# A change to a kernel

A Trainium2 kernel in raw Bass. Each change is traced through the code before it is run; then its result is given, and at the end why.

## The inputs

From the reference program:

~~~python
D_MODEL = 1024
BATCH = 1
SEQ = 1024
DEPTH = 2
CTX_LEN = 256
GRID_W = 64
NORM_EPS = 1e-6
MLSTM_WIDTH = 512
MLSTM_HEADS = 4
MLSTM_HEAD_DIM = MLSTM_WIDTH // MLSTM_HEADS
MLSTM_CHUNK = 64
RWKV_WIDTH = 512
RWKV_HEAD_DIM = 64
RWKV_HEADS = RWKV_WIDTH // RWKV_HEAD_DIM
RWKV_DECAY_LORA = 64
RWKV_ICLR_LORA = 64
RWKV_LN_EPS = 64e-5
HGRN_WIDTH = 512
HGRN_HEADS = 4
HGRN_CHUNK = 32
HYENA_WIDTH = 512
HYENA_BANDS = 16
HYENA_POS_DIM = 1 + 2 * HYENA_BANDS
HYENA_FILTER_HIDDEN = 64
HYENA_SIN_FREQ = 1.0
HYENA_FAST_DECAY = 0.3
HYENA_SLOW_DECAY = 1.5
HYENA_TARGET = 1e-2
HYENA_MOD_SHIFT = 0.05
EVEN_SPLITS = (MLSTM_WIDTH,) * 5 + (4 * MLSTM_HEADS,) + (RWKV_WIDTH,) * 4 + (2 * RWKV_DECAY_LORA, 2 * RWKV_ICLR_LORA)
EVEN_IN = sum(EVEN_SPLITS)
ODD_SPLITS = (HGRN_WIDTH,) * 5 + (HYENA_WIDTH,) * 4
ODD_IN = sum(ODD_SPLITS)
MIX_WIDTH_EVEN = MLSTM_WIDTH + RWKV_WIDTH
MIX_WIDTH_ODD = HGRN_WIDTH + HYENA_WIDTH
kernel_name = 'hybrid_mlstm_rwkv7_hgrn2_hyena_dit'
~~~

The reference program's inputs, by name, type and shape:

~~~text
x: float32 [1, 1024, 1024]
c: float32 [1, 1024]
ctx: float32 [1, 256, 1024]
c_ctx: float32 [1024]
l0_norm_g: float32 [1024]
l0_mod_w: float32 [1024, 3072]
l0_mod_b: float32 [3072]
l0_w_in: float32 [1024, 4880]
l0_w_out: float32 [1024, 1024]
l0_mlstm_conv_w: float32 [3, 1024]
l0_mlstm_gate_b: float32 [16]
l0_mlstm_norm_g: float32 [512]
l0_rwkv_mu: float32 [3, 512]
l0_rwkv_w0: float32 [2, 512]
l0_rwkv_w_up: float32 [2, 64, 512]
l0_rwkv_a0: float32 [2, 512]
l0_rwkv_a_up: float32 [2, 64, 512]
l0_rwkv_k_k: float32 [512]
l0_rwkv_k_a: float32 [512]
l0_rwkv_r_k: float32 [8, 64]
l0_rwkv_ln_w: float32 [512]
l0_rwkv_ln_b: float32 [512]
hgrn_lower_bounds: float32 [2, 512]
l1_norm_g: float32 [1024]
l1_mod_w: float32 [1024, 3072]
l1_mod_b: float32 [3072]
l1_w_in: float32 [1024, 4608]
l1_w_out: float32 [1024, 1024]
l1_hgrn_norm_g: float32 [512]
l1_hyena_short_w: float32 [3, 1536]
l1_hyena_short_b: float32 [1536]
l1_hyena_w1: float32 [33, 64]
l1_hyena_b1: float32 [64]
l1_hyena_w2: float32 [64, 64]
l1_hyena_b2: float32 [64]
l1_hyena_w3: float32 [64, 1024]
l1_hyena_bias: float32 [512]
final_norm_g: float32 [1024]
~~~

## The kernel

This version passes the check below. Parts that the changes do not touch are left out, as marked.

~~~python
from contextlib import ExitStack
import numpy as np
import concourse.bass as bass
from concourse import mybir
F32 = mybir.dt.float32
U32 = mybir.dt.uint32
ALU = mybir.AluOpType
ACT = mybir.ActivationFunctionType
AX = mybir.AxisListType
P = 128
D = 1024
KT = D // P
CTX, LAT = 256, 1024
TOK = CTX + LAT
TILES = TOK // P
CTX_TILES = CTX // P
W = 512
WT = W // P
# ... lines 19 to 24 left out
R_HEADS, R_DIM, R_CHUNK = 8, 64, 64
# ... lines 26 to 57 left out
class Program:
# ... lines 59 to 68 left out
        self.psum = ctx.enter_context(nc.psum_tensor("psum", [P, 8, BANK], F32))
        self.consts = self.keep("consts", [P, N_CONSTS])
        self.params = self.keep("params", [P, N_PARAMS])
    def keep(self, name, shape, dtype=F32):
        return self.ctx.enter_context(self.nc.sbuf_tensor(name, shape, dtype))
# ... lines 74 to 86 left out
    def const(self, name, rows=P):
        at, width = CONSTS[name]
        return self.consts[0:rows, at:at + width]
    def param(self, name, i, rows=P):
        at = PARAMS[name][0] + i
        return self.params[0:rows, at:at + 1]
# ... lines 93 to 97 left out
        def _(sp):
            for dst, of in copies:
                sp.dma_start(dst, of).then_inc(copied, 16)
            sp.wait_ge(copied, 16 * len(copies))
def stage_modulated_norm(p, layer, x, gate_dram, hT):
# ... lines 103 to 116 left out
    squares_ready = p.semaphore("norm_squares_ready")
# ... lines 118 to 127 left out
    with ExitStack() as local:
# ... lines 129 to 138 left out
        with nc.Block() as block:
# ... lines 140 to 183 left out
            def _(act):
                nc.scalar.activation(
                    silu[:, :, :], p.params[:, at_c:at_c + 16].rearrange("p (r k) -> p k r", r=2), ACT.Silu).then_inc(silu_ready, 1)
                for i in range(TILES):
                    act.wait_ge(x_loaded[i % SLOTS], 16 * (i // SLOTS + 1))
                    if i:
                        act.wait_ge(squares_ready, i)
                    nc.scalar.activation(junk[:, :], xt[:, i % SLOTS, :], ACT.Square,
                                         accum_out=stat[:, i, 0:1]).then_inc(squares_ready, 1)
                    act.wait_ge(mean_ready, i + 1)
                    nc.scalar.activation(stat[:, i, 2:3], stat[:, i, 1:2], ACT.Sqrt).then_inc(root_ready, 1)
# ... lines 195 to 206 left out
            def _(dve):
                def norm(i):
                    dve.wait_ge(squares_ready, i + 1)
# ... lines 210 to 248 left out
def stage_project(p, name, hT, w_dram, jobs, finish={}, silu={}, store={}, loads=(), norm=None):
# ... lines 250 to 258 left out
    roots_ready = p.semaphore("project_roots_ready")
# ... lines 260 to 285 left out
    with ExitStack() as local:
        weight = local.enter_context(nc.sbuf_tensor(f"project_weight_{name}", [P, SLOTS, KT, W], F32))
        if norm is not None:
            assert not finish
            squares = local.enter_context(nc.sbuf_tensor(f"project_squares_{name}", [P, 2, W], F32))
            stat = local.enter_context(nc.sbuf_tensor(f"project_stat_{name}", [P, 4, TILES, WT], F32))
            by_head = lambda a: a.rearrange("p (h n) -> p h n", h=WT)
        with nc.Block() as block:
            @block.sync
            def _(sp):
                for b, (col, width, *_) in enumerate(jobs):
                    if b >= SLOTS:
                        sp.wait_ge(products_ready, ends[b - SLOTS])
                    src = (p.dram[col].rearrange("(k p) n -> p k n", p=P) if isinstance(col, str)
                           else w_view[:, :, col:col + width])
                    sp.dma_start(weight[:, b % SLOTS, :, 0:width], src).then_inc(weight_loaded[b % SLOTS], 16)
# ... lines 302 to 316 left out
            def _(act):
                if norm is not None:
                    act.wait_ge(means_ready, 1)
                    nc.scalar.activation(stat[:, 2], stat[:, 1], ACT.Sqrt).then_inc(roots_ready, 1)
# ... lines 321 to 341 left out
            def _(dve):
# ... lines 343 to 347 left out
                if norm is not None:
# ... lines 349 to 352 left out
                    dve.wait_ge(roots_ready, 1)
                    then(nc.vector.reciprocal(stat[:, 3], stat[:, 2]))
                    for t in range(TILES):
                        wide = stat[:, 3, t, :].unsqueeze(2).broadcast_to([P, WT, P])
                        nc.vector.tensor_tensor(by_head(norm[:, t, :]), by_head(norm[:, t, :]), wide, ALU.mult).then_inc(normed, 1)
# ... lines 358 to 364 left out
            def _(pool):
                for dst, of in loads:
                    nc.gpsimd.dma_start(dst, of).then_inc(side_loaded, 16)
                if norm is not None:
                    for b in range(2):
                        for t in range(TILES):
# ... lines 371 to 375 left out
                            nc.gpsimd.tensor_tensor(norm[:, t, :], norm[:, t, :], jobs[b][3][:, t, :], ALU.mult).then_inc(gated, 1)
# ... lines 377 to 389 left out
    before, here, after = taps
# ... lines 391 to 398 left out
def stage_gate_rows(p, gate_i, gate_f, rows, carry):
# ... lines 400 to 407 left out
    with ExitStack() as local:
# ... lines 409 to 415 left out
        with nc.Block() as block:
# ... lines 417 to 430 left out
            def _(dve):
# ... lines 432 to 440 left out
                nc.vector.tensor_scalar(gate_f[:, :], gate_f[:, :], p.param("gate_b_f", 0, R), None, ALU.add).then_inc(biased, 1)
# ... lines 442 to 472 left out
def stage_gate_columns(p, rows, carry, sel, cols, carry_wide):
# ... lines 474 to 479 left out
    with nc.Block() as block:
        @block.tensor
        def _(pe):
            for n, name in enumerate(kinds):
                for c in range(TILES):
                    last = nc.tensor.transpose(p.psum[:, n, c * R:(c + 1) * R], rows[name][:, c * P:(c + 1) * P],
                                               p.const("ident")[0:R, 0:R])
                last.then_inc(turned, 1)
            for r in range(2 * M_HEADS):
                last = nc.tensor.matmul(p.psum[:, 4, r * TILES:(r + 1) * TILES], sel[0:R, r * P:(r + 1) * P],
                                        carry[:, :], start=True, stop=True)
            last.then_inc(turned, 1)
        @block.vector
        def _(dve):
            for n in range(4):
                dve.wait_ge(turned, n + 1)
                nc.vector.tensor_copy(cols[:, n], p.psum[:, n, 0:TILES * R].rearrange("p (c r) -> p c r", r=R)).then_inc(copied, 1)
            dve.wait_ge(turned, 5)
            nc.vector.tensor_copy(carry_wide[:, :, :],
                                              p.psum[:, 4, 0:8 * TILES].rearrange("p (r c) -> p r c", c=TILES)).then_inc(copied, 1)
def stage_turn(p, kT, k_tok):
# ... lines 501 to 504 left out
    with nc.Block() as block:
        @block.tensor
        def _(pe):
            for i in range(TILES):
                if i >= 8:
                    pe.wait_ge(copied, i - 7)
                for h in range(WT):
                    last = nc.tensor.transpose(p.psum[:, i % 8, h * P:(h + 1) * P], kT[:, h, i * P:(i + 1) * P],
                                               p.const("ident"))
                last.then_inc(turned, 1)
        @block.scalar
        def _(act):
            for i in range(TILES):
                act.wait_ge(turned, i + 1)
                nc.scalar.copy(k_tok[:, i, :, :], p.psum[:, i % 8, :].rearrange("p (h n) -> p h n", h=WT)).then_inc(copied, 1)
# ... lines 520 to 523 left out
def stage_mlstm_scan(p, qT, kT, k_tok, v_aug, rows, cols, carry_wide, sel, caps, y):
    nc = p.nc
    H, C = M_HEADS, M_CHUNK
# ... lines 527 to 538 left out
    with ExitStack() as local:
# ... lines 540 to 544 left out
        keys = sb("keys", [P, 2, H, P])
        num = sb("num", [P, 2, H, P + 1])
        den = sb("den", [P, 2, 3, H])
        with nc.Block() as block:
            @block.tensor
            def _(pe):
# ... lines 551 to 562 left out
                for i, (d, c) in enumerate(steps):
# ... lines 564 to 588 left out
                    for h in range(H):
                        last = nc.tensor.matmul(p.psum[:, update[0] + h // 2, (h % 2) * (P + 1):(h % 2 + 1) * (P + 1)],
                                                keys[:, i % 2, h, :], v_aug[:, c, h, :], start=True, stop=True)
                    last.then_inc(sig["update_ready"], 1)
            @block.scalar
            def _(act):
                for i, (d, c) in enumerate(steps):
                    act.wait_ge(sig["capped"], H * (i + 1))
                    if i >= 2:
                        act.wait_ge(sig["inside_ready"], i - 1)
                    nc.scalar.activation(weight[:, i % 2], capped[:, i % 2], ACT.Exp).then_inc(sig["weights_exp"], 1)
            @block.gpsimd
            def _(pool):
                for i, (d, c) in enumerate(steps):
                    if i >= 2:
                        pool.wait_ge(sig["update_ready"], i - 1)
                    nc.gpsimd.tensor_tensor(
                        keys[:, i % 2], k_tok[:, c], col(3, c, d).unsqueeze(2).broadcast_to([P, H, P]), ALU.mult).then_inc(sig["keys_scaled"], 1)
# ... lines 607 to 662 left out
def stage_heads_rmsnorm(p, y, gate, gate_dram, tiles, heads_eps):
    nc = p.nc
    H = WT
    p.begin_stage()
    squares = p.semaphore("hn_squares")
    sums = p.semaphore("hn_sums")
    roots = p.semaphore("hn_roots")
    done = p.semaphore("hn_done")
    gate_loaded = p.semaphore("hn_gate_loaded")
    with ExitStack() as local:
        sq = local.enter_context(nc.sbuf_tensor(f"hn_squares_t{len(tiles)}", [P, 2, W], F32))
        st = local.enter_context(nc.sbuf_tensor(f"hn_stat{len(tiles)}", [P, TILES, 3, H], F32))
        with nc.Block() as block:
            @block.sync
            def _(sp):
                sp.dma_start(gate, gate_dram).then_inc(gate_loaded, 16)
            @block.scalar
            def _(act):
                for i, t in enumerate(tiles):
                    if i >= 2:
                        act.wait_ge(sums, 2 * i - 2)
                    nc.scalar.activation(sq[:, i % 2, :], y[:, t, :], ACT.Square).then_inc(squares, 1)
                for i, t in enumerate(tiles):
                    act.wait_ge(sums, 2 * i + 2)
                    nc.scalar.activation(st[:, i, 1, :], st[:, i, 1, :], ACT.Sqrt).then_inc(roots, 1)
            @block.gpsimd
            def _(pool):
                pool.wait_ge(gate_loaded, 16)
                for i, t in enumerate(tiles):
                    pool.wait_ge(squares, i + 1)
                    nc.gpsimd.tensor_tensor(y[:, t, :], y[:, t, :], gate[:, t, :], ALU.mult).then_inc(done, 1)
            @block.vector
            def _(dve):
                for i, t in enumerate(tiles):
                    dve.wait_ge(squares, i + 1)
# ... lines 698 to 700 left out
                for i, t in enumerate(tiles):
                    dve.wait_ge(roots, i + 1)
# ... lines 703 to 707 left out
def stage_turn_back(p, y, tiles, scale, shift, factor, mix, first, offset=0):
# ... lines 709 to 714 left out
    with ExitStack() as local:
        mixT = local.enter_context(nc.sbuf_tensor(f"back_mixT{first}_{len(tiles)}", [P, WT, TOK], F32))
        with nc.Block() as block:
            @block.tensor
            def _(pe):
                for i, t in enumerate(tiles):
                    if i >= 8:
                        pe.wait_ge(copied, WT * (i - 7))
                    for h in range(WT):
                        last = nc.tensor.transpose(p.psum[:, i % 8, h * P:(h + 1) * P], y[:, t, h * P:(h + 1) * P],
                                                   p.const("ident"))
                    last.then_inc(turned, 1)
            @block.scalar
            def _(act):
                for i, t in enumerate(tiles):
                    act.wait_ge(turned, i + 1)
                    for h in range(WT):
                        nc.scalar.activation(mixT[:, h, offset + t * P:offset + (t + 1) * P],
                                                         p.psum[:, i % 8, h * P:(h + 1) * P], ACT.Identity,
                                                         scale=scale(h), bias=shift(h) if shift else 0.0).then_inc(copied, 1)
            @block.gpsimd
            def _(pool):
                if factor is not None:
                    for i, t in enumerate(tiles):
                        pool.wait_ge(copied, WT * (i + 1))
                        out = mixT[:, :, t * P:(t + 1) * P]
                        nc.gpsimd.tensor_tensor(out, out, factor[:, :, t * P:(t + 1) * P], ALU.mult).then_inc(multiplied, 1)
            @block.sync
            def _(sp):
                sp.wait_ge(copied, WT * len(tiles))
                if factor is not None:
                    sp.wait_ge(multiplied, len(tiles))
                at = offset + tiles[0] * P
                sp.dma_start(mix[first:first + WT, :, at:TOK].rearrange("k p t -> p k t"), mixT[:, :, at:TOK]).then_inc(stored, 16)
                sp.wait_ge(stored, 16)
def mlstm_branch(p, free, hT, mix):
    nc = p.nc
    w_in = p.dram["l0_w_in"]
    with ExitStack() as outer:
        so = lambda name, shape: outer.enter_context(nc.sbuf_tensor(name, shape, F32))
        y = so("m_y", [P, TILES, W])
        with ExitStack() as inner:
# ... lines 757 to 764 left out
            with ExitStack() as gates:
                sg = lambda name, shape: gates.enter_context(nc.sbuf_tensor(name, shape, F32))
                gate_rows = sg("m_gates", [GATE_ROWS, 2, TOK])
                with ExitStack() as raws:
                    raw = raws.enter_context(nc.sbuf_tensor("m_raw", [P, WT, TOK], F32))
                    conv = lambda out, which: (lambda then, j: conv3(
                        nc, then, out[:, j, :], raw[:, j, :], [p.param("conv_w", 8 * tap + WT * which + j) for tap in range(3)]))
# ... lines 772 to 780 left out
                    def _(pool):
                        nc.gpsimd.memset(v_aug[:, :, :, P:P + 1], 1.0)
# ... lines 783 to 792 left out
        stage_project(p, "mo", hT, w_in, [
            (3 * W, W, ACT.Sigmoid, gate_o, True, (0, TILES)), (4 * W, W, ACT.Silu, gate_z, True, (0, TILES))], norm=y)
        stage_turn_back(p, y, range(TILES), lambda h: p.param("m_norm_g", h), None, None, mix, 0)
R_CHUNKS = TOK // R_CHUNK
R_PAIRS = R_HEADS // 2
# ... lines 798 to 805 left out
        before = (s < t) if d == 0 else (s > t)
# ... lines 807 to 816 left out
def const_spread():
    out = np.zeros((2 * TILES, TILES, P), np.float32)
    for i in range(TILES):
        for h in range(2):
            out[2 * i + h, i, R_DIM * h:R_DIM * (h + 1)] = 1
# ... lines 822 to 829 left out
        def _(dve):
            mu = p.params[:, at:at + 12]
            nc.vector.tensor_scalar(taps[:, 0, :], mu, 0.5, None, ALU.mult).then_inc(made, 1)
            nc.vector.tensor_scalar(taps[:, 1, :], mu, -1.0, 1.0, ALU.mult, ALU.add).then_inc(made, 1)
def token_shift(nc, raw, outs, taps, which):
    def finish(then, j):
        n = which * WT + j
        for i, (rows, out) in enumerate(outs):
            side, here = taps[rows, 0, n:n + 1], taps[rows, 1, n:n + 1]
            last = conv3(nc, then, out[:, j, :], raw[rows, j, :], [side, here, side])
            if i < len(outs) - 1:
                then(last)
        return last
    return finish
def lora_products(nc, p, up, down, d, j, bank):
    for n, (at, width) in enumerate(GROUPS):
# ... lines 846 to 852 stand in the diff
    lora_ready = p.semaphore("rp_lora_ready")
    lora_read = p.semaphore("rp_lora_read")
    logs_ready = p.semaphore("rp_logs_ready")
    exps_ready = p.semaphore("rp_exps_ready")
    squares_ready = p.semaphore("rp_squares_ready")
    norms_ready = p.semaphore("rp_norms_ready")
    roots_ready = p.semaphore("rp_roots_ready")
    inverse_ready = p.semaphore("rp_inverse_ready")
    inverse_turned = p.semaphore("rp_inverse_turned")
    inverse_copied = p.semaphore("rp_inverse_copied")
    inverse_spread = p.semaphore("rp_inverse_spread")
    spread_loaded = p.semaphore("rp_spread_loaded")
    raw_keys_ready = p.semaphore("rp_raw_keys_ready")
    pair_done = p.semaphore("rp_pair_done")
    r_loaded, kr_loaded = p.semaphores("rp_r_loaded", 2), p.semaphores("rp_kr_loaded", 2)
    kk_ready = p.semaphore("rp_kk_ready")
    kk_moved = p.semaphores("rp_kk_moved", 2)
    half_e = -float(np.exp(-0.5))
    with ExitStack() as local:
        sb = lambda name, shape: local.enter_context(nc.sbuf_tensor(f"rp_{name}{d}", shape, F32))
        log_w, rate, decay = sb("log_w", [P, TOK]), sb("rate", [P, TOK]), sb("decay", [P, TOK])
        kk_buffers, norm, grown = sb("kk", [P, 2, TOK]), sb("norm", [P, TOK]), sb("grown", [P, TOK])
        carry_on = sb("carry_on", [P, TOK])
        r_in, kr_in = sb("r_in", [P, 2, TOK]), sb("kr_in", [P, 2, TOK])
        if d == 0:
            norms, inverse_rows, spread = sb("norms", [P, 3, 2 * TILES]), sb("inverse_rows", [2 * TILES, P]), sb("spread", [2 * TILES, TOK])
        chunked = lambda a: a.rearrange("p (c t) -> p c t", t=R_CHUNK)
        order = slice(None) if d == 0 else slice(None, None, -1)
        first, last_of_chunk = (0, R_CHUNK - 1) if d == 0 else (R_CHUNK - 1, 0)
        with nc.Block() as block:
            @block.sync
            def _(sp):
                if d == 0:
                    sp.dma_start(spread[:, :], p.dram["const_spread"]).then_inc(spread_loaded, 16)
                for j in range(R_PAIRS):
                    if j >= 2:
                        sp.wait_ge(pair_done, j - 1)
                    sp.dma_start(r_in[:, j % 2, :], r_dram[j]).then_inc(r_loaded[j % 2], 16)
                    sp.dma_start(kr_in[:, j % 2, :], kr_dram[j]).then_inc(kr_loaded[j % 2], 16)
                    if d == 1:
                        sp.dma_start(kk_buffers[:, j % 2, :], kk_dram[j]).then_inc(kk_moved[j % 2], 16)
                if d == 0:
                    for j in range(R_PAIRS):
                        sp.wait_ge(kk_ready, j + 1)
                        sp.dma_start(kk_dram[j], kk_buffers[:, j % 2, :]).then_inc(kk_moved[j % 2], 16)
                    for slot in range(2):
# ... lines 899 to 904 stand in the diff
                    lora_products(nc, p, up[:, 0], down[:, 0], d, j, 0)
# ... lines 906 to 916 stand in the diff
                    pe.wait_ge(spread_loaded, 16)
                    pe.wait_ge(inverse_copied, j + 1)
                    for t in range(TILES):
# ... lines 920 to 937 stand in the diff
                    for n, (at, width) in enumerate(GROUPS):
                        nc.scalar.activation(rate[:, at:at + width], p.psum[:, 3 + n, 0:width], ACT.Sigmoid,
                                             bias=p.param("r_a0", WT * d + j)).then_inc(lora_read, 1)
                    if d == 0:
                        act.wait_ge(inverse_turned, j + 1)
                        nc.scalar.copy(inverse_rows[:, :], p.psum[0:2 * TILES, 7, 0:P]).then_inc(inverse_copied, 1)
                    act.wait_ge(logs_ready, j + 1)
                    nc.scalar.activation(log_w[:, :], log_w[:, :], ACT.Exp).then_inc(exps_ready, 1)
# ... lines 946 to 951 stand in the diff
                def then(instruction):
                    made[0] += 1
                    instruction.then_inc(chain, 1)
# ... lines 955 to 969 stand in the diff
                    dve.wait_ge(lora_read, 6 * (j + 1))
                    then(nc.vector.tensor_scalar(log_w[:, :], log_w[:, :], half_e, None, ALU.mult))
                    then(nc.vector.tensor_tensor_scan(decay[:, order], carry_on[:, order], log_w[:, order], 0.0, ALU.mult, ALU.add))
                    nc.vector.tensor_tensor(log_w[:, :], decay[:, :], log_w[:, :], ALU.subtract).then_inc(logs_ready, 1)
                    if d == 0:
# ... lines 975 to 980 stand in the diff
                    dve.wait_ge(exps_ready, 3 * (j + 1))
                    for q in range(2):
                        rows = slice(R_DIM * q, R_DIM * q + R_DIM)
                        nc.vector.tensor_tensor(queries[rows, j, :, q, :], chunked(kk[rows, :]), chunked(log_w[rows, :]), ALU.mult)
                        nc.vector.tensor_tensor(queries[rows, j, :, 1 - q, :], chunked(grown[rows, :]), chunked(rT[rows, :]), ALU.mult)
                    then(nc.vector.tensor_copy(chunk_decay[:, j, :], chunked(grown[:, :])[:, :, last_of_chunk]))
                    then(nc.vector.tensor_tensor(norm[:, :], kk, rate[:, :], ALU.mult))
                    for q in range(2):
                        rows = slice(R_DIM * q, R_DIM * q + R_DIM)
                        last = nc.vector.scalar_tensor_tensor(keys[rows, j, :, q, :], chunked(norm[rows, :]), -1.0, chunked(decay[rows, :]),
                                                              ALU.mult, ALU.mult)
                    then(last)
                    then(nc.vector.tensor_scalar(rate[:, :], rate[:, :], p.param("r_k_a", j), mix_k[:, j:j + 1], ALU.mult, ALU.add))
                    then(nc.vector.tensor_tensor(rate[:, :], rate[:, :], krT, ALU.mult))
                    for q in range(2):
                        rows = slice(R_DIM * q, R_DIM * q + R_DIM)
                        last = nc.vector.tensor_tensor(keys[rows, j, :, 1 - q, :], chunked(rate[rows, :]), chunked(decay[rows, :]), ALU.mult)
                    last.then_inc(pair_done, 1)
                    dve.wait_ge(pair_done, j + 1)
def stage_rwkv_scan(p, d, queries, keys, vT, chunk_decay, y):
    nc = p.nc
    C, J = R_CHUNK, R_PAIRS
# ... lines 1003 to 1015 left out
    with ExitStack() as local:
# ... lines 1017 to 1037 left out
        with nc.Block() as block:
            @block.sync
            def _(sp):
                sp.dma_start(own[:, :], p.dram["const_rwkv"][:, d * R_MASKS:(d + 1) * R_MASKS]).then_inc(masks_loaded, 16)
            @block.tensor
            def _(pe):
                for i in range(0, N, 2):
                    def turn(lane, what, turned):
                        for j in range(J):
                            last = nc.tensor.transpose(bank(lane, 3)[:, j * P:(j + 1) * P], what(j, steps[i + lane]), p.const("ident"))
                        last.then_inc(turned, 1)
                    def between_levels(n):
                        for lane in range(2):
                            s = i + lane
                            if n == 0:
                                turn(lane, lambda j, c: keys[:, j, c, :, :].rearrange("p k t -> p (k t)"), sig["keys_turned"])
# ... lines 1054 to 1056 left out
                            elif n == 2:
                                pe.wait_ge(sig["v_copied"], s + 1)
                                turn(lane, lambda j, c: queries[:, j, c, :, :].rearrange("p k t -> p (k t)"), sig["queries_turned"])
# ... lines 1060 to 1066 left out
                    for lane in range(2):
# ... lines 1068 to 1071 left out
                        for j, q in both:
                            nc.tensor.matmul(bank(lane, q)[:, j * P:(j + 1) * P], keys[part(q), j, c, :, :],
                                             queries[part(q), j, c, :, :], start=True, stop=True)
                        for j, q in both:
                            last = nc.tensor.matmul(bank(lane, 2)[part(q), j * C:(j + 1) * C], queries[part(q), j, c, q, :],
                                                    keys[part(q), j, c, q, :], start=True, stop=True)
# ... lines 1078 to 1106 left out
                    for lane in range(2):
# ... lines 1108 to 1115 left out
                        for j, q in both:
                            nc.tensor.matmul(output(j, q), queries[part(q), j, c, 1 - q, :], state[part(q), j, :], start=(j == 0), stop=False)
# ... lines 1118 to 1161 left out
            def _(dve):
# ... lines 1163 to 1170 left out
                for i in range(0, N, 2):
# ... lines 1172 to 1195 left out
                    for lane in range(2):
# ... lines 1197 to 1203 left out
                        nc.vector.tensor_tensor(
                            state[:, :, :], state[:, :, :], chunk_decay[:, :, c].unsqueeze(2).broadcast_to([P, J, C]), ALU.mult).then_inc(sig["state_ready"], 1)
# ... lines 1206 to 1210 left out
def stage_rwkv_bonus(p, r_dram, kr_dram, vT, down, up, mix_k, bonus):
# ... lines 1212 to 1219 left out
    r_loaded, kr_loaded = p.semaphores("rp_r_loaded", 2), p.semaphores("rp_kr_loaded", 2)
    with ExitStack() as local:
# ... lines 1222 to 1224 left out
        r_in, kr_in = sb("r_in", [P, 2, TOK]), sb("kr_in", [P, 2, TOK])
        with nc.Block() as block:
            @block.sync
            def _(sp):
                for j in range(R_PAIRS):
                    if j >= 2:
                        sp.wait_ge(products_ready, j - 1)
                    sp.dma_start(r_in[:, j % 2, :], r_dram[j]).then_inc(r_loaded[j % 2], 16)
                    sp.dma_start(kr_in[:, j % 2, :], kr_dram[j]).then_inc(kr_loaded[j % 2], 16)
            @block.tensor
            def _(pe):
                for j in range(R_PAIRS):
# ... lines 1237 to 1240 left out
                    lora_products(nc, p, up[:, 1], down[:, 1], 0, j, 0)
                    lora_products(nc, p, up[:, 1], down[:, 1], 1, j, 3).then_inc(rates_ready, 1)
                    pe.wait_ge(products_ready, j + 1)
                    for n, (at, width) in enumerate(GROUPS):
                        nc.tensor.matmul(p.psum[:, n, 0:width], p.const("head_ones"),
                                                         rates[:, 0, at:at + width], start=True, stop=True).then_inc(sums_ready, 1)
            @block.scalar
            def _(act):
                for j in range(R_PAIRS):
                    act.wait_ge(rates_ready, j + 1)
                    if j:
                        act.wait_ge(sums_ready, 3 * j)
                    for d in range(2):
                        for n, (at, width) in enumerate(GROUPS):
                            nc.scalar.activation(rates[:, d, at:at + width], p.psum[:, 3 * d + n, 0:width],
                                                                 ACT.Sigmoid, bias=p.param("r_a0", WT * d + j)).then_inc(rates_read, 1)
            @block.vector
            def _(dve):
# ... lines 1259 to 1263 left out
                then(nc.vector.tensor_scalar(double[:, :], mix_k[:, :], 2.0, None, ALU.mult))
                for j in range(R_PAIRS):
# ... lines 1266 to 1268 left out
                    dve.wait_ge(kr_loaded[j % 2], 16 * (j // 2 + 1))
                    then(nc.vector.tensor_tensor(r0, r0, rates[:, 1, :], ALU.add))
                    then(nc.vector.tensor_scalar(r0, r0, p.param("r_k_a", j), double[:, j:j + 1], ALU.mult, ALU.add))
                    then(nc.vector.tensor_tensor(r0, r0, kr_in[:, j % 2, :], ALU.mult))
                    nc.vector.scalar_tensor_tensor(r0, r0, p.param("r_r_k", j), r_in[:, j % 2, :], ALU.mult, ALU.mult).then_inc(products_ready, 1)
                    for n, (at, width) in enumerate(GROUPS):
                        dve.wait_ge(sums_ready, 3 * j + n + 1)
                        for rows, late in ((slice(0, R_DIM), R_CHUNK), (slice(R_DIM, P), 0)):
# ... lines 1277 to 1279 left out
def stage_rwkv_layernorm(p, y, bonus, factor, factor_dram):
    nc = p.nc
    H = R_HEADS
# ... lines 1283 to 1288 left out
    roots = p.semaphore("rl_roots")
    chain = p.semaphore("dve_chain")
    factor_loaded = p.semaphore("rl_factor_loaded")
    with ExitStack() as local:
# ... lines 1293 to 1295 left out
        wide = lambda a: a.unsqueeze(2).broadcast_to([P, H, R_DIM])
        with nc.Block() as block:
            @block.sync
            def _(sp):
                sp.dma_start(factor, factor_dram).then_inc(factor_loaded, 16)
                sp.wait_ge(factor_loaded, 16)
            @block.tensor
            def _(pe):
                for t in range(TILES):
                    if t >= 8:
                        pe.wait_ge(added, t - 7)
                    for j in range(WT):
                        last = nc.tensor.transpose(p.psum[:, t % 8, j * P:(j + 1) * P], bonus[:, j, t * P:(t + 1) * P], p.const("ident"))
                    last.then_inc(turned, 1)
            @block.scalar
            def _(act):
                for t in range(TILES):
                    act.wait_ge(centred, t + 1)
                    if t >= 2:
                        act.wait_ge(sums, t - 1)
                    nc.scalar.activation(sq[:, t % 2, :], y[:, t, :], ACT.Square).then_inc(squared, 1)
                act.wait_ge(sums, TILES)
                nc.scalar.activation(st[:, :, 2, :], st[:, :, 2, :], ACT.Sqrt).then_inc(roots, 1)
            @block.vector
            def _(dve):
# ... lines 1321 to 1325 left out
                for t in range(TILES + 1):
                    if t < TILES:
# ... lines 1328 to 1332 left out
                        then(nc.vector.tensor_scalar(st[:, t, 1, :], st[:, t, 0, :], 1.0 / R_DIM, None, ALU.mult))
                        nc.vector.tensor_tensor(yt, yt, wide(st[:, t, 1, :]), ALU.subtract).then_inc(centred, 1)
                    if t:
                        dve.wait_ge(squared, t)
                        then(nc.vector.tensor_reduce(st[:, t - 1, 3, :], by_head(sq[:, (t - 1) % 2, :]), AX.X, ALU.add))
                        nc.vector.tensor_scalar(st[:, t - 1, 2, :], st[:, t - 1, 3, :], 1.0 / R_DIM, R_LN_EPS, ALU.mult, ALU.add).then_inc(sums, 1)
                dve.wait_ge(roots, 1)
# ... lines 1340 to 1343 left out
def rwkv_branch(p, arena, hT, mix, spill):
# ... lines 1345 to 1347 left out
    operands = lambda a: a.rearrange("p (j c k t) -> p j c k t", j=R_PAIRS, c=R_CHUNKS, k=2)
    wide = lambda a: a.rearrange("p (j t) -> p j t", j=WT)
    with ExitStack() as outer:
        so = lambda name, shape: outer.enter_context(nc.sbuf_tensor(name, shape, F32))
        vT = so("r_vT", [P, WT, R_CHUNK + TOK])
        down, up = so("r_down", [P, 2, TOK]), so("r_up", [P, 2, W])
        taps, mix_k = so("r_taps", [P, 2, 12]), so("r_mix_k", [P, WT])
        chunk_decay = so("r_chunk_decay", [P, R_PAIRS, R_CHUNKS])
        raw, shifted = wide(free[:, 0:WT * TOK]), wide(free[:, WT * TOK:])
        stage_shift_taps(p, taps)
        spilled = lambda n: spill[n].rearrange("k p t -> p k t")
        every, even, odd = slice(0, P), slice(0, R_DIM), slice(R_DIM, P)
        parts = ([(every, shifted)], [(every, shifted)], [(even, vT[even, :, R_CHUNK:]), (odd, vT[odd, :, 0:TOK])])
        stage_project(
            p, "r", hT, w_in,
            [(M_IN + i * W, W, ACT.Silu if i == 3 else ACT.Copy, raw, False, GROUPS) for i in range(4)]
            + [(M_IN + 4 * W, P, ACT.Tanh, down[:, 0], False, GROUPS), (M_IN + 4 * W + P, P, ACT.Copy, down[:, 1], False, GROUPS)],
            finish={i: token_shift(nc, raw, outs, taps, i) for i, outs in enumerate(parts)},
            store={0: lambda j: (spill[1, j], shifted[:, j, :]), 1: lambda j: (spill[2, j], shifted[:, j, :]),
                   3: lambda j: (spill[0, j], raw[:, j, :])},
            loads=[(up[:, 0, :], p.dram["w_up"]), (up[:, 1, :], p.dram["a_up"])])
        with nc.Block() as block:
            @block.vector
            def _(dve):
                nc.vector.memset(vT[even, :, 0:R_CHUNK], 0.0)
                nc.vector.memset(vT[odd, :, TOK:], 0.0)
                at = PARAMS["r_k_a"][0]
                nc.vector.tensor_scalar(mix_k[:, :], p.params[:, at:at + WT], -1.0, 1.0, ALU.mult, ALU.add)
# ... lines 1376 to 1382 stand in the diff
        stage_rwkv_layernorm(p, y, bonus, factor, spilled(0))
        stage_turn_back(p, y, range(TILES), lambda h: p.param("r_ln_w", h), lambda h: p.param("r_ln_b", h), factor, mix, WT)
LAT_GROUPS = ((256, 512, 0), (768, 512, 512))
LAT_TILES = range(CTX_TILES, TILES)
FILTER_HIDDEN, FILTER_POS, BANDS = 64, 33, 16
def stage_output(p, layer, arena, mix, gate_dram, x, tiles, x_out, stored, final_gain=None):
    nc = p.nc
    p.begin_stage()
    rows_loaded = p.semaphores("out_rows_loaded", KT)
    loaded = p.semaphore("out_loaded")
# ... lines 1393 to 1396 left out
    squares_ready = p.semaphore("out_squares_ready")
    roots_ready = p.semaphore("out_roots_ready")
# ... lines 1399 to 1402 left out
    with ExitStack() as local:
# ... lines 1404 to 1413 left out
        with nc.Block() as block:
# ... lines 1415 to 1453 left out
            def _(act):
                if final_gain is not None:
                    for i in range(len(tiles)):
                        act.wait_ge(summed, i + 1)
                        if i:
                            act.wait_ge(squares_ready, i)
                        nc.scalar.activation(junk[:, :], res[:, i % 2, :], ACT.Square,
                                                                accum_out=stat[:, i, 0:1]).then_inc(squares_ready, 1)
                        act.wait_ge(roots_ready, 2 * i + 1)
                        nc.scalar.activation(stat[:, i, 2:3], stat[:, i, 1:2], ACT.Sqrt).then_inc(roots_ready, 1)
            @block.vector
            def _(dve):
# ... lines 1466 to 1471 left out
                for i, t in enumerate(tiles):
# ... lines 1473 to 1482 left out
                    if final_gain is not None:
                        dve.wait_ge(squares_ready, i + 1)
                        nc.vector.tensor_scalar(stat[:, i, 1:2], stat[:, i, 0:1], 1.0 / D, EPS, ALU.mult, ALU.add).then_inc(roots_ready, 1)
                        dve.wait_ge(roots_ready, 2 * i + 2)
# ... lines 1487 to 1494 left out
        before = (s < t) if d == 0 else (s > t)
# ... lines 1496 to 1509 left out
            def _(act):
                act.wait_ge(chain, 3)
                nc.scalar.activation(t[:, 1:3, :], t[:, 1:3, :], ACT.Exp).then_inc(exps, 1)
# ... lines 1513 to 1531 left out
def stage_hgrn(p, arena, qT, gates, v, bound, y):
    nc = p.nc
    H, C, L = G_HEADS, G_CHUNK, G_LEVELS
# ... lines 1535 to 1545 left out
    SLOT = L * LAT + LAT + TOK
    slot = lambda u: arena[:, (u % 2) * SLOT:(u % 2 + 1) * SLOT]
    level = lambda u, n: slot(u)[:, n * LAT:(n + 1) * LAT]
    q_decayed = lambda u: slot(u)[:, L * LAT:(L + 1) * LAT]
    k_decayed = lambda u: slot(u)[:, (L + 1) * LAT:]
# ... lines 1551 to 1554 left out
    with ExitStack() as local:
# ... lines 1556 to 1563 left out
        keys = sb("keys", [P, 2, P])
        masks = local.enter_context(nc.sbuf_tensor("g_masks", [P, (2 * L + 1) * P], mybir.dt.uint8))
        mask = lambda d, n: masks[:, (2 * L if n == L else d * L + n) * P:][:, 0:P].unsqueeze(1).broadcast_to([P, 4, P])
        with nc.Block() as block:
            @block.sync
            def _(sp):
                sp.dma_start(slot(1)[:, 0:(2 * L + 1) * P], p.dram["const_hgrn"]).then_inc(masks_loaded, 16)
            @block.scalar
            def _(act):
# ... lines 1573 to 1588 left out
                for u, (d, h) in enumerate(units):
# ... lines 1590 to 1595 left out
                    for i, c in enumerate(scan_order(d, TILES, CTX_TILES)):
# ... lines 1597 to 1599 left out
                        nc.scalar.copy(keys[:, i % 2, :], p.psum[:, 4 + i % 2, 0:P]).then_inc(sig["keys_copied"], 1)
# ... lines 1601 to 1621 left out
            def _(dve):
# ... lines 1623 to 1661 left out
                def scale_keys(u, n):
                    d, h = units[u]
                    if n < L:
                        _, keyed = halves(level(u, n), n, d)
                        _, kk = halves(k[:, u % 2, CTX:TOK], n, d)
                        dve.wait_ge(sig["exps_ready"], u * (UP + 1) + n + 2)
                        nc.vector.tensor_tensor(keyed, keyed, kk, ALU.mult).then_inc(sig["keyed"], 1)
                dve.wait_ge(masks_loaded, 16)
                then(nc.vector.tensor_copy(masks[:, :], slot(1)[:, 0:(2 * L + 1) * P]))
# ... lines 1671 to 1708 left out
            def _(pe):
                for u, (d, h) in enumerate(units):
# ... lines 1711 to 1730 left out
                    for i, c in enumerate(scan_order(d, TILES, CTX_TILES)):
# ... lines 1732 to 1734 left out
                        nc.tensor.transpose(p.psum[:, 4 + i % 2, 0:P], k_decayed(u)[:, c * C:(c + 1) * C],
                                                                    p.const("ident")).then_inc(sig["keys_turned"], 1)
# ... lines 1737 to 1749 left out
def hgrn_branch(p, arena, hT, mix):
    nc = p.nc
    w_in = p.dram["l1_w_in"]
    with ExitStack() as outer:
        so = lambda name, shape: outer.enter_context(nc.sbuf_tensor(name, shape, F32))
# ... lines 1755 to 1774 left out
F_TILES = LAT // 2 // P
def const_hyena():
# ... lines 1777 to 1788 left out
    down = np.stack([m.reshape(KT, P, F_TILES, P).transpose(2, 1, 0, 3).reshape(F_TILES, P, LAT) for m in (cos, sin)], axis=2)
    up = np.stack([m.T.reshape(F_TILES, P, LAT) for m in (cos, sin)], axis=2)
# ... lines 1791 to 1820 left out
            def _(sp):
                for dst, name in ((positions, "positions"), (w1, "l1_hyena_w1"), (w2, "l1_hyena_w2"), (w3, "l1_hyena_w3")):
                    sp.dma_start(dst[:, :], p.dram[name]).then_inc(loaded, 16)
                for t in range(KT):
                    if t >= 2:
                        sp.wait_ge(windowed, 2 * (t - 1))
                    sp.dma_start(window[:, t % 2, :], p.dram["window"][t]).then_inc(window_loaded[t % 2], 16)
# ... lines 1828 to 1846 left out
            def _(act):
                for layer in range(2):
                    act.wait_ge(reduced, layer + 1)
                    nc.scalar.activation(hidden[:, :], angle[:, :], ACT.Sin).then_inc(hidden_ready, 1)
                for t in range(KT):
                    act.wait_ge(windowed, 2 * (t + 1))
                    if t >= 2:
                        act.wait_ge(summed, 2 * (t - 1))
                    nc.scalar.activation(size[:, t % 2], taps[:, t % 2], ACT.Abs).then_inc(absolute, 1)
            @block.gpsimd
            def _(pool):
                for t in range(KT):
                    pool.wait_ge(absolute, t + 1)
                    for n in range(2):
                        if t + n:
                            pool.wait_ge(summed, 2 * t + n)
                        if t + n:
                            nc.gpsimd.tensor_tensor(magnitudes[:, :], magnitudes[:, :], size[:, t % 2, n], ALU.add).then_inc(summed, 1)
                        else:
                            nc.gpsimd.tensor_copy(magnitudes[:, :], size[:, 0, 0]).then_inc(summed, 1)
# ... lines 1867 to 1900 left out
        before, here, after = (p.param("short_w", 3 * WT * tap + n) for tap in range(3))
# ... lines 1902 to 1904 left out
        last = nc.vector.scalar_tensor_tensor(o[:, 0:LAT - 1], r[:, 1:LAT], after, o[:, 0:LAT - 1], ALU.mult, ALU.add)
# ... lines 1906 to 1917 left out
        def _(pe):
            for t in range(KT):
                at = slice((t % 4) * P, (t % 4 + 1) * P)
                for j in range(WT):
                    by_parity = uT[:, j, :].rearrange("p (n e) -> p e n", e=2)
                    last = nc.tensor.transpose(p.psum[:, t, j * P:(j + 1) * P], by_parity[:, t // 4, at], p.const("ident"))
                last.then_inc(turned, 1)
        @block.scalar
        def _(act):
            for t in range(KT):
                act.wait_ge(turned, t + 1)
                nc.scalar.copy(u_tok[:, t, :], p.psum[:, t, :]).then_inc(copied, 1)
        @block.gpsimd
        def _(pool):
            nc.gpsimd.tensor_tensor(x0T[:, :, :], x0T[:, :, :], zT[:, :, :], ALU.mult)
# ... lines 1933 to 1946 left out
            def _(sp):
                for f in range(F_TILES):
                    if f >= 2:
                        sp.wait_ge(sums_ready, 2 * (f - 1))
                    sp.dma_start(matrix[:, f % 2], p.dram["transform"][f]).then_inc(loaded[f % 2], 16)
# ... lines 1952 to 1965 left out
            def _(act):
                for m in range(2 * F_TILES):
                    act.wait_ge(sums_ready, m + 1)
                    if m:
                        act.wait_ge(combined, m)
                    nc.scalar.copy(odd[:, :, :], p.psum[:, 4 * (m % 2) + 2:4 * (m % 2) + 4, :]).then_inc(odd_copied, 1)
# ... lines 1972 to 1998 left out
def stage_transform_back(p, real, imag, magnitudes, uT, x0T, mix):
# ... lines 2000 to 2002 left out
    norms_ready = p.semaphore("b_norms_ready")
# ... lines 2004 to 2009 left out
    with ExitStack() as local:
        matrix = local.enter_context(nc.sbuf_tensor("b_matrix", [P, 2, 2, LAT], F32))
        norm = local.enter_context(nc.sbuf_tensor("b_norm", [P, 2, WT], F32))
        with nc.Block() as block:
            @block.sync
            def _(sp):
                for f in range(F_TILES):
                    if f >= 2:
                        sp.wait_ge(used, f - 1)
                    sp.dma_start(matrix[:, f % 2], p.dram["transform_back"][f]).then_inc(loaded[f % 2], 16)
                sp.wait_ge(done, WT)
                sp.dma_start(mix[WT:2 * WT, :, CTX:TOK].rearrange("k p t -> p k t"), uT[:, :, :]).then_inc(stored, 16)
                sp.wait_ge(stored, 16)
            @block.tensor
            def _(pe):
# ... lines 2025 to 2027 left out
                last.then_inc(norms_ready, 1)
                pe.wait_ge(norms_ready, 2)
# ... lines 2030 to 2042 left out
            def _(dve):
                dve.wait_ge(norms_ready, 1)
                nc.vector.tensor_scalar(norm[:, 0, :], p.psum[:, 0, 0:WT], float(LAT), None, ALU.mult).then_inc(chain, 1)
                dve.wait_ge(chain, 1)
                nc.vector.reciprocal(norm[:, 1, :], norm[:, 0, :]).then_inc(norms_ready, 1)
                for j in range(WT):
                    nc.vector.tensor_scalar(uT[:, j, :], uT[:, j, :], p.param("y_bias", j), None, ALU.mult).then_inc(biased, 1)
                dve.wait_ge(norms_ready, 2)
# ... lines 2051 to 2058 left out
def hyena_branch(p, arena, hT, mix):
# ... lines 2060 to 2063 left out
    with ExitStack() as outer:
        so = lambda name, shape: outer.enter_context(nc.sbuf_tensor(name, shape, F32))
# ... lines 2066 to 2164 left out
~~~

## The check

Each version is built for the chip and then run in the instruction-level simulator with its race detector on. The run must end, and the outputs must be finite and agree with the reference within bounds. A version can fail by a data race, a semaphore race, a deadlock, NaN or inf, wrong values, a read of memory that it has not written, or a refusal by the build. The simulator fills memory that was never written with NaN and refuses most reads of bytes that still belong to an earlier tile.

## Change 1, to the kernel above

~~~diff
--- before.py
+++ after.py
@@ -846,7 +846,7 @@
         last = nc.tensor.matmul(p.psum[:, bank + n, 0:width], up[64 * d:64 * d + 64, j * P:(j + 1) * P],
                                 down[64 * d:64 * d + 64, at:at + width], start=True, stop=True)
     return last
-def stage_rwkv_prepare(p, d, r_dram, kr_dram, kk_dram, down, up, mix_k, queries, keys, chunk_decay):
+def stage_rwkv_prepare(p, d, r_dram, kr_dram, kk_dram, down, up, mix_k, queries, keys, chunk_decay, squares):
     nc = p.nc
     p.begin_stage()
     chain = p.semaphore("dve_chain")
@@ -899,6 +899,14 @@
                         sp.wait_ge(kk_moved[slot], 16 * R_PAIRS // 2)
             @block.tensor
             def _(pe):
+                def sum_squares(j):
+                    pe.wait_ge(squares_ready, j + 1)
+                    for t in range(TILES):
+                        last = nc.tensor.matmul(p.psum[:, 6, 2 * t:2 * t + 2], squares[:, t * P:(t + 1) * P],
+                                                p.const("head_ones")[:, 0:P:R_DIM], start=True, stop=True)
+                    last.then_inc(norms_ready, 1)
+                if d == 0:
+                    sum_squares(0)
                 for j in range(R_PAIRS):
                     if j:
                         pe.wait_ge(lora_read, 6 * j)
@@ -906,11 +914,6 @@
                     lora_products(nc, p, up[:, 1], down[:, 1], d, j, 3).then_inc(lora_ready, 1)
                     if d == 1:
                         continue
-                    pe.wait_ge(squares_ready, j + 1)
-                    for t in range(TILES):
-                        last = nc.tensor.matmul(p.psum[:, 6, 2 * t:2 * t + 2], norm[:, t * P:(t + 1) * P],
-                                                p.const("head_ones")[:, 0:P:R_DIM], start=True, stop=True)
-                    last.then_inc(norms_ready, 1)
                     pe.wait_ge(inverse_ready, j + 1)
                     nc.tensor.transpose(p.psum[0:2 * TILES, 7, 0:P], norms[:, 2, :], p.const("ident")).then_inc(inverse_turned, 1)
                     pe.wait_ge(lora_read, 6 * j + 3)
@@ -920,18 +923,22 @@
                         last = nc.tensor.matmul(p.psum[:, t // 4, (t % 4) * P:(t % 4 + 1) * P], spread[:, t * P:(t + 1) * P],
                                                 inverse_rows[:, :], start=True, stop=True)
                     last.then_inc(inverse_spread, 1)
+                    if j + 1 < R_PAIRS:
+                        sum_squares(j + 1)
                     pe.wait_ge(kk_ready, j + 1)
             @block.scalar
             def _(act):
+                def roots(j):
+                    act.wait_ge(raw_keys_ready, j + 1)
+                    nc.scalar.activation(squares[:, :], kk_buffers[:, j % 2, :], ACT.Square).then_inc(squares_ready, 1)
+                    act.wait_ge(norms_ready, j + 1)
+                    nc.scalar.activation(norms[:, 0, :], p.psum[:, 6, 0:2 * TILES], ACT.Sqrt).then_inc(roots_ready, 1)
+                if d == 0:
+                    roots(0)
                 for j in range(R_PAIRS):
+                    act.wait_ge(lora_ready, j + 1)
                     if j:
                         act.wait_ge(pair_done, j)
-                    if d == 0:
-                        act.wait_ge(raw_keys_ready, j + 1)
-                        nc.scalar.activation(norm[:, :], kk_buffers[:, j % 2, :], ACT.Square).then_inc(squares_ready, 1)
-                        act.wait_ge(norms_ready, j + 1)
-                        nc.scalar.activation(norms[:, 0, :], p.psum[:, 6, 0:2 * TILES], ACT.Sqrt).then_inc(roots_ready, 1)
-                    act.wait_ge(lora_ready, j + 1)
                     for n, (at, width) in enumerate(GROUPS):
                         nc.scalar.activation(log_w[:, at:at + width], p.psum[:, n, 0:width], ACT.Sigmoid,
                                              bias=p.param("r_w0", WT * d + j)).then_inc(lora_read, 1)
@@ -946,6 +953,8 @@
                     nc.scalar.activation(grown[:, :], decay[:, :], ACT.Exp).then_inc(exps_ready, 1)
                     act.wait_ge(exps_ready, 3 * j + 2)
                     nc.scalar.activation(decay[:, :], decay[:, :], ACT.Exp, scale=-1.0).then_inc(exps_ready, 1)
+                    if d == 0 and j + 1 < R_PAIRS:
+                        roots(j + 1)
             @block.vector
             def _(dve):
                 made = [0]
@@ -955,15 +964,20 @@
                     dve.wait_ge(chain, made[0])
                 then(nc.vector.memset(carry_on[:, :], 1.0))
                 then(nc.vector.memset(chunked(carry_on[:, :])[:, :, first], 0.0))
+                def raw_keys(j):
+                    dve.wait_ge(kr_loaded[j % 2], 16 * (j // 2 + 1))
+                    if j >= 2:
+                        dve.wait_ge(kk_moved[j % 2], 16 * (j // 2))
+                    nc.vector.tensor_scalar(kk_buffers[:, j % 2, :], kr_in[:, j % 2, :], p.param("r_k_k", j), None,
+                                            ALU.mult).then_inc(raw_keys_ready, 1)
+                if d == 0:
+                    raw_keys(0)
                 for j in range(R_PAIRS):
                     dve.wait_ge(r_loaded[j % 2], 16 * (j // 2 + 1))
                     dve.wait_ge(kr_loaded[j % 2], 16 * (j // 2 + 1))
                     rT, krT = r_in[:, j % 2, :], kr_in[:, j % 2, :]
                     kk = kk_buffers[:, j % 2, :]
                     if d == 0:
-                        if j >= 2:
-                            dve.wait_ge(kk_moved[j % 2], 16 * (j // 2))
-                        nc.vector.tensor_scalar(kk, krT, p.param("r_k_k", j), None, ALU.mult).then_inc(raw_keys_ready, 1)
                         dve.wait_ge(roots_ready, j + 1)
                         then(nc.vector.tensor_scalar(norms[:, 1, :], norms[:, 0, :], 1e-12, None, ALU.max))
                         nc.vector.reciprocal(norms[:, 2, :], norms[:, 1, :]).then_inc(inverse_ready, 1)
@@ -975,6 +989,8 @@
                         dve.wait_ge(inverse_spread, j + 1)
                         spread_inverse = p.psum[:, 0:3, :].rearrange("p b n -> p (b n)")[:, 0:TOK]
                         nc.vector.tensor_tensor(kk, kk, spread_inverse, ALU.mult).then_inc(kk_ready, 1)
+                        if j + 1 < R_PAIRS:
+                            raw_keys(j + 1)
                         dve.wait_ge(kk_ready, j + 1)
                     else:
                         dve.wait_ge(kk_moved[j % 2], 16 * (j // 2 + 1))
@@ -1376,7 +1392,8 @@
         y = so("r_y", [P, TILES, W])
         queries, keys = operands(arena[:, 0:KT * TOK]), operands(free)
         for d in range(2):
-            stage_rwkv_prepare(p, d, spill[1], spill[2], spill[3], down, up, mix_k, queries, keys, chunk_decay)
+            stage_rwkv_prepare(p, d, spill[1], spill[2], spill[3], down, up, mix_k, queries, keys, chunk_decay,
+                               y.rearrange("p t n -> p (t n)")[:, 0:TOK])
             stage_rwkv_scan(p, d, queries, keys, vT, chunk_decay, y)
         bonus, factor = wide(arena[:, 0:WT * TOK]), wide(free[:, 0:WT * TOK])
         stage_rwkv_bonus(p, spill[1], spill[2], vT, down, up, mix_k, bonus)
~~~

### Trace

**Step 1. The hunks in order.**
- Signature: `stage_rwkv_prepare` gains `squares`.
- PE: `sum_squares(j)` is defined. It reads `squares` instead of `norm` and writes bank 6. It is called for 0 ahead of the loop, and for j+1 after `inverse_spread`, before `pe.wait_ge(kk_ready, j + 1)`. The old inline block is removed.
- ACT: `roots(j)` holds Square and Sqrt. It is called for 0 ahead of the loop and for j+1 after the last Exp. The `lora_ready` wait now precedes the `pair_done` wait.
- DVE: `raw_keys(j)` holds the `kr_loaded` wait, the `kk_moved` wait and the write of `kk_buffers[:, j % 2, :]`. It is called for 0 ahead of the loop and for j+1 right after the `kk_ready` increment. The old inline lines are removed.
- Call site: `squares` is the first TOK columns of `y`.
- The SP block is not touched.

**Step 2. The new operand.** `y` is `[P, TILES, W]` = [128, 10, 512] F32, so the flattened form is [128, 5120] and `[:, 0:TOK]` is [128, 1280]. Square writes all 1280 columns. PE reads `squares[:, t * P:(t + 1) * P]` for t = 0..9, which is exactly those columns. This is an SBUF stationary operand, as `norm` was, with output [128, 2] in bank 6. Who writes before the first read? ACT does, under `squares_ready`, and PE waits `squares_ready >= 1`. Under d = 1 no `squares` access exists, so the d = 0 result in `y` is left alone. Under d = 0 `y` holds nothing yet that the printed code needs. The shape and lifetime questions end here without a fault.

**Step 3. First trip, j = 0.**
- DVE: `raw_keys(0)` waits `kr_loaded[0] >= 16`, writes slot 0, and `raw_keys_ready` = 1. It then waits `roots_ready >= 1`.
- ACT: `roots(0)` writes `squares`, so `squares_ready` = 1, then waits `norms_ready >= 1`.
- PE: `sum_squares(0)` fills bank 6, so `norms_ready` = 1.
- ACT: Sqrt gives `roots_ready` = 1. It then waits `lora_ready >= 1`.
- PE: `lora_products` go into banks 0-2 and 3-5, so `lora_ready` = 1. PE waits `inverse_ready >= 1`.
- DVE gives `inverse_ready` = 1. PE transposes into bank 7. ACT copies it after its six Sigmoids, giving `lora_read` = 6 and `inverse_copied` = 1.
- PE writes the spread into banks 0-2, so `inverse_spread` = 1, then enters `sum_squares(1)` waiting `squares_ready >= 2`.
- DVE, having given `logs_ready` = 1, multiplies kk, so `kk_ready` = 1. It runs `raw_keys(1)`: `kr_loaded[1] >= 16` is met, j < 2 so there is no `kk_moved` wait, and `raw_keys_ready` = 2.
- ACT does its three Exps, giving `exps_ready` = 3, then `roots(1)`, giving `squares_ready` = 2. PE answers `norms_ready` = 2, and ACT gives `roots_ready` = 2.
- DVE finishes the trip with `pair_done` = 1.

The trip completes.

**Step 4. Are the early writes ordered in that trip?**
- `squares` is rewritten by `roots(1)` while PE may be reading it? ACT had passed `norms_ready >= 1`, which the last matmul of `sum_squares(0)` raised, and matmuls complete in order.
- `norms[:, 0, :]` is rewritten by Sqrt 1. DVE's read of it precedes `inverse_ready` = 1, then `inverse_turned` = 1, which ACT waited for.
- Bank 6 is rewritten by `sum_squares(1)`. ACT's read of it raised `roots_ready` = 1, which DVE waited on before `inverse_ready`, and PE waited on that.
- Banks 0-2 in the next trip: PE still waits `kk_ready >= 1`, the increment of the DVE read of those banks.
- `log_w` and `rate` in trip 1 are written by ACT after `pair_done >= 1`.

No unordered pair shows among these.

**Step 5. SP's order against the moved wait.** The SP program for d = 0 is, in order: the spread load; loads for j = 0 and 1; `sp.wait_ge(pair_done, j - 1)` with j = 2, that is `pair_done >= 1`, then loads of pair 2; the same wait with j = 3, that is `pair_done >= 2`, then loads of pair 3. Only after that loop does it reach `sp.wait_ge(kk_ready, j + 1)` and `sp.dma_start(kk_dram[j], kk_buffers[:, j % 2, :]).then_inc(kk_moved[j % 2], 16)`. So the first increment of `kk_moved[0]` sits behind `pair_done >= 2`. Does the moved `raw_keys` tolerate that?

**Step 6. Middle trip, j = 1, on DVE.** `roots_ready >= 2` is met. DVE runs norms, reciprocal, the `lora_read >= 12` wait, scan and `logs_ready` = 2. PE and ACT go through as in step 3, so `inverse_spread` = 2 and `kk_ready` = 2. Because `j + 1 < R_PAIRS` (2 < 4), DVE calls `raw_keys(2)`:
- `kr_loaded[0] >= 32`: SP's pair-2 load was released by `pair_done` = 1, so this is met.
- `if j >= 2: dve.wait_ge(kk_moved[j % 2], 16 * (j // 2))` becomes `kk_moved[0] >= 16`.

At this moment `pair_done` = 1. The second increment is `last.then_inc(pair_done, 1)` at the end of trip 1, later in the same DVE program. SP stands at `pair_done >= 2` before its pair-3 load and has issued no store of kk. The d = 1 increment of `kk_moved` is in a branch not taken. Thus DVE waits for SP's kk store, and SP waits for DVE's end of trip 1. The cycle has no other way out.

In the old placement the same wait ran at the head of trip 2, after `pair_done` = 2, so SP could already have passed its load loop and stored pair 0. That slack has gone.

**Step 7. The other engines at that point.** ACT finishes its Exps, enters `roots(2)` and waits `raw_keys_ready >= 3`. PE is in `sum_squares(2)` waiting `squares_ready >= 3`. Neither raises `pair_done` or `kk_moved`, so neither can free the pair.

**Step 8. Could something else surface earlier?** Semaphore counts: `squares_ready`, `norms_ready`, `roots_ready` and `raw_keys_ready` each have one incrementing engine, one per trip. Swapping ACT's `lora_ready` and `pair_done` waits only reorders two waits, and both still precede the Sigmoids. `lora_products` and the body of `begin_stage` are unchanged or unseen and do not bear on the cycle. Trip 3 is never reached.

**Step 9. Weighing.** The ordering checks on `squares`, `norms` and bank 6 hold for the trips that run. The circular wait `kk_moved[0] >= 16` against `pair_done >= 2` is fixed by program order on DVE and SP, so it arises on every schedule, in trip j = 1 of the first direction. The forecast is a hang in the d = 0 prepare stage.

Verdict before the run: it deadlocks (chance of passing: 3 in 100).

### Result

The version deadlocked.

~~~text
DeadlockException: Deadlock detected!
simulate(): machine quiescent with 44 timeline(s) still parked — deadlock:
  core 0 I-3931: parked on SemWait { wait: SyncWait { sync_type: semaphore, id: 217, ant_name: Some("rp_pair_done_12"), wait_mode: sem_ge_imm, wait_value: Some(2), wait_reg: None }, receive_overhead_ns: 0 }
  core 0 I-4012: parked on SemWait { wait: SyncWait { sync_type: semaphore, id: 208, ant_name: Some("rp_squares_ready_12"), wait_mode: sem_ge_imm, wait_value: Some(3), wait_reg: None }, receive_overhead_ns: 29 }
  core 0 I-4120: parked on SemWait { wait: SyncWait { sync_type: semaphore, id: 216, ant_name: Some("rp_raw_keys_ready_12"), wait_mode: sem_ge_imm, wait_value: Some(3), wait_reg: None }, receive_overhead_ns: 8 }
[cut]
~~~

## Trying a fix

Step 6 found this cycle: `rp_pair_done_12` at 2 is SP's wait before the pair-3 load; `rp_squares_ready_12` at 3 is PE's and `rp_raw_keys_ready_12` at 3 ACT's, both behind `raw_keys(2)`. Moving SP's first two stores ahead of its `pair_done` waits keeps the early `raw_keys`.

~~~diff
--- before.py
+++ after.py
@@ -887,4 +887,7 @@
                 for j in range(R_PAIRS):
                     if j >= 2:
+                        if d == 0:
+                            sp.wait_ge(kk_ready, j - 1)
+                            sp.dma_start(kk_dram[j - 2], kk_buffers[:, j % 2, :]).then_inc(kk_moved[j % 2], 16)
                         sp.wait_ge(pair_done, j - 1)
                     sp.dma_start(r_in[:, j % 2, :], r_dram[j]).then_inc(r_loaded[j % 2], 16)
@@ -893,5 +896,5 @@
                         sp.dma_start(kk_buffers[:, j % 2, :], kk_dram[j]).then_inc(kk_moved[j % 2], 16)
                 if d == 0:
-                    for j in range(R_PAIRS):
+                    for j in range(R_PAIRS - 2, R_PAIRS):
                         sp.wait_ge(kk_ready, j + 1)
                         sp.dma_start(kk_dram[j], kk_buffers[:, j % 2, :]).then_inc(kk_moved[j % 2], 16)
~~~

Stores 0 and 1 now need only `kk_ready` at 1 and 2, which DVE raises before `raw_keys(2)` and `raw_keys(3)`, so both `kk_moved` waits can end. Stores 2 and 3 follow the loop; each slot still totals 32, and its second increment follows DVE's wait for 16. The loads keep their `pair_done` guards. The remaining risk is a fault in trips 2 and 3 or in the borrowed `y`, which the hang hid; the printed waits suggest none. Chance of passing: 90 in 100.

The patched version passed the check.

The pass confirms that the cycle is gone and that no second fault shows in the later trips or in the borrowed `y`; the patched version was not run on a chip. The patch cures the fault and gives up nothing of the change: DVE raises each `kk_ready` count ahead of the same trip's `pair_done`, so the loads wait for nothing new. One sentence above needs a correction: store 1 does not need only `kk_ready` at 2, since in SP's order it also stands behind `sp.wait_ge(pair_done, j - 1)` with j = 2. That wait needs `pair_done` at 1, which DVE raises at the end of trip 0, before `raw_keys(3)`, so it closes no cycle. The two hunks were run only together. No other printed place needs mending.

## Why change 1 failed

Two program orders decide the case: a wait cannot end when the increment it needs stands, on another engine, behind a wait for something that the first engine raises only later. Before the change DVE's `kk_moved` wait for pair 2 ran at the head of trip 2, after `pair_done` = 2, which let SP leave its load loop and store pair 0.

A chip would hang too (not run): the Trainium skill's page "Debugging Trainium Hangs" lists unsatisfiable semaphore waits as a cause, and "DMA: Bandwidth & Descriptors" puts a DMA's wait on the issuing sequencer.

The trace in hindsight. The forecast was right. Step 6 decided it, with step 5 laying out SP's order, and step 7 named the counts at which PE and ACT stood. The numbers of these steps hold on recount, as do the ten tiles giving 1280 columns. Step 8 touches the unseen `begin_stage`, but nothing rests on it. The pass of the patched version, which runs all the trips, leaves the `squares`, `norms` and bank 6 orderings of steps 2 and 4 without a reported fault in the simulator; the trace named no second fault.

To carry over. When a block is hoisted one trip earlier in a software pipeline, take each wait that moves with it and find where its increment sits in the other engine's program. Check that no wait ahead of that increment needs, directly or through another engine, something that the hoisting engine raises only after the hoisted wait.
